# A change to a kernel

A Trainium2 kernel in raw Bass. Each change is traced through the code before it is run; then its result is given, and at the end why.

## The inputs

From the reference program:

~~~python
D_MODEL = 1024
BATCH = 1
SEQ = 512
DEPTH = 1
CHUNK = 64
D_CONV = 1024
CONV_WIDTH = 3
HEAD_DIM = 64
N_HEADS = 16
D_ATT = N_HEADS * HEAD_DIM
Q_BLOCK = 128
N_GROUPS = 4
EXPERTS_PER_GROUP = 8
N_EXPERTS = N_GROUPS * EXPERTS_PER_GROUP
TOP_K = 2
D_EXPERT = 512
MOE_BLOCK = 256
EPS = 1e-6
SPLITS = (D_CONV, D_CONV, D_CONV, D_ATT, D_ATT, D_ATT, N_HEADS, D_MODEL, D_MODEL)
D_IN_PROJ = sum(SPLITS)
DEPTH_2 = 2
RMS_EPS = 1e-6
M_HEADS = 4
M_HEAD_DIM = D_MODEL // 4
M_WIDTH = M_HEADS * M_HEAD_DIM
CONV_K = 4
P_GROUPS = 4
P_WINDOWS = (2, 4, 8, 16)
P_GROUP_DIM = D_MODEL // 4
P_WIDTH = P_GROUPS * P_GROUP_DIM
A_IN = 3 * M_WIDTH + 2 * M_HEADS + 2 * P_WIDTH
A_OUT_IN = M_WIDTH + P_WIDTH
C_HEADS = 8
QK_NOPE = 128
QK_ROPE = 64
QK_HEAD = QK_NOPE + QK_ROPE
V_HEAD = 128
Q_LORA = 384
KV_LORA = 256
C_WIDTH = C_HEADS * V_HEAD
C_IN = Q_LORA + KV_LORA + QK_ROPE + C_WIDTH
ROPE_THETA = 10000.0
N_A = (DEPTH_2 + 1) // 2
N_C = DEPTH_2 // 2
_drawn_inputs = setup_inputs
def setup_inputs(seed=0):
    out = dict(first_inputs(seed))
    for name, value in second_inputs(seed + 1).items():
        if name != "x":
            out[name + "_2"] = value
    return out
def setup_inputs(seed=0):
    import zlib
    import numpy as np
    out = dict(_drawn_inputs(seed))
    spreads = {}
    factors = {'conv_b': 3.604,
     'a_norm_g_2': 2.745,
     'a_conv_b_2': 4.515,
     'a_head_norm_g_2': 7.774,
     'a_skip_2': 8.0,
     'c_norm_g_2': 8.0,
     'c_q_norm_g_2': 8.0,
     'c_kv_norm_g_2': 8.0,
     'c_qn_g_2': 8.0,
     'c_kn_g_2': 8.0}
    for name, (base, spread) in spreads.items():
        noise = np.random.default_rng([zlib.crc32(name.encode()), seed]).standard_normal(out[name].shape)
        drawn = base * np.exp(spread * noise) if base else spread * noise
        out[name] = __import__('jax').numpy.asarray(drawn.astype(out[name].dtype))
    for name, factor in factors.items():
        out[name] = (out[name] * factor).astype(out[name].dtype)
    return out
~~~

## The kernel

This version passes the check below. Parts that the changes do not touch are left out, as marked.

~~~python
from contextlib import ExitStack
import numpy as np
import concourse.bass as bass
from concourse import mybir
F32 = mybir.dt.float32
F32R = mybir.dt.float32r
BF16 = mybir.dt.bfloat16
I32 = mybir.dt.int32
ALU = mybir.AluOpType
ACT = mybir.ActivationFunctionType
AX_X = mybir.AxisListType.X
P = 128
SEQ = 512
D = 1024
TT = SEQ // P
KC = D // P
# ... lines 17 to 25 left out
TOPK = 2
OVF = SEQ * TOPK // CAP - 1
# ... lines 28 to 36 left out
CIN = (QL + KVL + ROPE) // 2
HALF = ROPE // 2
LAST_KEYS = 10
C_SCALE = QKH ** -0.5
LO = 32
BASE = 16512
# ... lines 43 to 48 stand in the diff
C_ID, C_UP, C_ONE, C_CAUSAL, C_CAUSALT, C_BLOCK, C_IOTA, C_INVF, C_RCNT, C_BACK, C_ROW, C_SPARE, C_END = (
    0, 128, 256, 384, 512, 640, 768, 832, 864, 928, 936, 944, 945)
VECS = ["norm_mix_g", "conv_w0", "conv_w1", "conv_w2", "conv_b", "norm_ffn_g", "a_norm_g", "a_conv_w0",
        "a_conv_w1", "a_conv_w2", "a_conv_w3", "a_conv_b", "a_head_norm_g", "a_skip", "a_pool_scale", "c_norm_g"]
V_QN = len(VECS) * KC
V_KVN = V_QN + QL // P
# ... lines 55 to 62 left out
def constants():
# ... lines 64 to 73 left out
    rows = np.arange(TOPK)[:, None] * SEQ + np.arange(TT)[None, :] * P
    c[:, C_ROW:C_SPARE] = rows.reshape(-1)[None, :] + r[:, None] + 1
    c[:, C_SPARE] = TOPK * SEQ + r + 1
# ... lines 77 to 84 left out
def head_steps():
    n, steps, before = H1 * TT, [], ("qk", 0)
    after = {("qk", j): ("qk", j + 1) if j == 6 else ("gatt", j // 2) if j % 2 else ("v1", (j + 1) // 2) for j in range(1, 7)}
    after |= {("v1", s): ("qk", 2 * s + 1) for s in range(4)} | {("gatt", s): ("qk", 2 * s + 2) for s in range(3)}
    after |= {("qk", 6): ("v1", 3), ("v1", 3): ("qk", 7), ("qk", 7): ("gatt", 3), ("gatt", 3): ("att_out", 0)}
    for w in range(KC):
# ... lines 91 to 103 left out
        weight = [1 if key[0] == "v1" else 2 for key, _ in groups]
        place = [(sum(weight[:k + 1]) * len(items) - 1) // sum(weight) for k in range(len(groups))]
        for e, item in enumerate(items):
# ... lines 107 to 109 left out
            for key, _ in here:
# ... lines 111 to 124 left out
def outputs_in_order():
    o = [("hT", 0, j) for j in range(KC)]
# ... lines 127 to 130 left out
    for i, _, done, _, pt, out in head_steps():
# ... lines 132 to 136 left out
    o += [("h2T", 1, TT - 1), ("logits", 0), ("ranks", 0), ("table", 0), ("table", 1)]
    o += [("hT", 1, j) for j in range(KC)] + [("xm", j) for j in range(KC)]
# ... lines 139 to 164 left out
def banks_of(order):
    beside = {key for _, _, done, _, _, _ in head_steps() for key in done}
    used, place, turn, dense = [0] * 8, {}, 0, 0
    for key in order:
# ... lines 169 to 186 left out
        elif key[0] == "logits":
# ... lines 188 to 197 left out
def build_kernel(nc, t):
    with ExitStack() as ctx:
# ... lines 200 to 202 left out
            return at(name, list(shape), dt, A0 + i * BIG + extra)
        sems = {}
        def sem(name):
            if name not in sems:
                sems[name] = ctx.enter_context(nc.semaphore(name))
            return sems[name]
# ... lines 209 to 214 stand in the diff
        place = [MISC]
        def misc(name, shape, dt):
            size = int(np.prod(shape[1:])) * (2 if dt == BF16 else 4)
            x = at(name, shape, dt, place[0])
            place[0] += -(-size // 32) * 32
# ... lines 220 to 238 left out
        tok_w = misc("tok_w", [P, 2, TT], F32)
# ... lines 240 to 250 left out
        def temp(name, i, shape=(P, 512), dt=F32, extra=0):
            return at(name, list(shape), dt, T0 + i * 2048 + extra)
        ident = const[:, C_ID:C_UP]
        def vcol(name, j):
            i = VECS.index(name) * KC + j
            return vec[:, i:i + 1]
        x_tok = big("x_tok", 2, shape=(P, TT, D))
        hT_hi = [big("h1T_hi", 0, F32R), big("h2T_hi", 0, F32R), big("h3T_hi", 4, F32R)]
# ... lines 259 to 269 left out
        x1_tok = big("x1_tok", 6, shape=(P, TT, D))
# ... lines 271 to 290 left out
        junk2 = big("junk2", 5, shape=(P, D))
# ... lines 292 to 296 left out
        xT = temp("xT", 4, (P, KC, CAP))
        sg, hx = temp("sg", 6, (P, FC, CAP)), temp("hx", 6, (P, FC, CAP), extra=1024)
        hxs = temp("hxs", 7, (P, FC, 2 * CAP), F32R)
        y_low = temp("y_low", 8, (CAP, D))
        hxs_last = temp("hxs_last", 0, (P, FC, 2 * CAP), F32R)
        down_hi_last = big("down_hi_last", 3, F32R, (P, FC, D))
# ... lines 303 to 308 stand in the diff
        les2 = temp("les2", 2, (P, TT, EPG), extra=256)
        cand = temp("cand", 2, (P, TT, EPG), extra=512)
        one1 = temp("one1", 2, (P, TT, EPG), extra=768)
        one2 = temp("one2", 2, (P, TT, EPG), extra=1024)
        one_g = temp("one_g", 2, (P, TT, NG), extra=1280)
        cand_g = temp("cand_g", 2, (P, TT, NG), extra=1408)
        eg = temp("eg", 2, (P, TT, NG), extra=1536)
        wide = temp("wide", 3, (P, TT, NG, EPG))
        hot = temp("hot", 4, (P, TOPK, TT, NG, EPG))
        hots = temp("hots", 5, (P, TT, NG, EPG), BF16)
        novf, incl, first, ones_e = (temp(n, 5, (P, NE), extra=512 + 128 * i) for i, n in enumerate(("novf", "incl", "first", "ones_e")))
        hot_block = temp("hot_block", 6, (P, TOPK * TT, NBLK))
        hot_slot = temp("hot_slot", 7, (P, TOPK * TT, CAP))
# ... lines 322 to 325 left out
        starts_e = temp("starts_e", 9, (P, TOPK * TT, NE))
# ... lines 327 to 329 left out
        y1_tok, y2_tok = big("y1_tok", 0, shape=(P, TT, D)), big("y2_tok", 1, shape=(P, TT, D))
        x2g_tok = big("x2g_tok", 7, shape=(P, TT, D))
# ... lines 332 to 392 left out
        y_dram = nc.dram_tensor("y_dram", (TOPK * SEQ + CAP, D), F32).ap()
# ... lines 394 to 421 left out
        for _, here, _, _, _, _ in head_steps():
            for key, _ in here:
# ... lines 424 to 434 left out
        slices1 = len(slices)
# ... lines 436 to 464 left out
        def ring_view(ring, n):
            _, parts, cols = slices[n]
            return ring[n % RINGS][:, 0:parts * cols].rearrange("p (c n) -> p c n", c=parts)
# ... lines 468 to 481 left out
        def bank_of(key):
            return bank[place_of[key][0]]
        def open_bank(pe, key):
# ... lines 485 to 487 left out
            return bank[b]
        def until_made(eng, key):
            eng.wait_ge(results, order[key] + 1)
            return bank_of(key)
        def until_taken(eng, key):
            b, n = place_of[key]
            eng.wait_ge(drained[b], n + 1)
        def took(ins, key):
            return ins.then_inc(drained[place_of[key][0]], 1)
        def gains_of(n):
            key = next(k for k, m in slice_no.items() if m == n)
            return [vcol("c_norm_g", 4 * key[2] + c) for c in range(slices[n][1])]
        plan = head_steps()
        in_pieces = {slice_no[key] for _, _, _, now, _, _ in plan for key, _ in now}
        def splits_before(n):
            return sum(PIECES if m in in_pieces else 1 for m in range(n))
        def landings(n):
            return sum(16 * (len(slices[m][0]) if isinstance(slices[m][0], tuple) else 1) for m in range(n % RINGS, n + 1, RINGS))
# ... lines 506 to 508 left out
        w_landed = [sem(f"w_landed{r}") for r in range(RINGS)]
        w_hi_made, w_lo_made = sem("w_hi_made"), sem("w_lo_made")
        loaded = sem("loaded")
# ... lines 512 to 514 left out
        ssq_made, var_made, root_made, normed = sem("ssq_made"), sem("var_made"), sem("root_made"), sem("normed")
# ... lines 516 to 534 left out
        turned_of = lambda x: turned[:, :].rearrange("p (c n) -> p c n", c=KC)[:, :, half_rows(x)]
# ... lines 536 to 545 left out
        moe_first = order[("hT", 1, 0)]
        def moe_drained(b):
            return len([key for key, (at_, _) in place_of.items() if at_ == b and order[key] < moe_first])
        @block.sync
        def _(sp):
            def load_slice(n):
                src, _, _ = slices[n]
                if n >= RINGS and n not in range(slices1, slices1 + RINGS):
# ... lines 554 to 558 left out
                if isinstance(src, tuple):
                    for b, part in enumerate(src):
                        sp.dma_start(ring_view(raw, n)[:, :, b * P:(b + 1) * P], part).then_inc(w_landed[n % RINGS], 16)
                else:
                    sp.dma_start(ring_view(raw, n), src).then_inc(w_landed[n % RINGS], 16)
# ... lines 564 to 581 left out
            for n in range(slices1):
# ... lines 583 to 586 left out
                if n == slice_no[("mix_out", 0, 0)]:
                    until_taken(sp, ("OT1", KC - 1))
                    sp.dma_start(x1_tok[:, :, :], x_v).then_inc(x_back, 16)
# ... lines 590 to 600 left out
            sp.wait_ge(results, order[("logits", 0)] + 1)
# ... lines 602 to 606 left out
            sp.dma_start(gfin[:, :], t["norm_final_g"].unsqueeze(0).to_broadcast([P, D])).then_inc(gfin_loaded, 16)
# ... lines 608 to 621 left out
            load_slice(slices1)
            load_slice(slices1 + 1)
            sp.wait_ge(down_done, NE - 1)
            load_slice(slices1 + 2)
            count, expert_of = over_values(sp)
            with sp.If(count > 0):
                with sp.Fori(0, OVF) as i:
                    with sp.If(count > i):
                        sp.wait_ge(sem("ovf_free"), i + 1)
                        e = expert_of(i)
                        sp.dma_start(ring_gate[0][:, :, :], gate_src(e)).then_inc(sem("ovf_gate"), 16)
                        sp.dma_start(ring_up[0][:, :, :], up_src(e)).then_inc(sem("ovf_up"), 16)
# ... lines 634 to 642 stand in the diff
            first3 = slice_no[("w_out2", 0, 0)]
            for n in range(slices1 + RINGS, n_slices):
                load_slice(n)
                if n == first3:
                    until_taken(sp, ("zp", KC - 1))
                    sp.wait_ge(x3_stored, 16 * TT)
# ... lines 649 to 658 left out
        def _(pool):
            steps = [0]
            def step(ins):
                steps[0] += 1
                ins.then_inc(pool_step, 1)
                pool.wait_ge(pool_step, steps[0])
# ... lines 665 to 674 left out
            for p in range(2):
                step(nc.gpsimd.memset(ys[p][0:1, :], 0.0))
                pool.dma_start(y_dram[TOPK * SEQ + p:TOPK * SEQ + p + 1, :], ys[p][0:1, :]).then_inc(scattered, 16)
            pool.wait_ge(h2_stored, 16 * TT)
            pool.wait_ge(results, order[("logits", 0)] + 1)
# ... lines 680 to 683 left out
            def scatter(p):
                pool.indirect_dma_start(out=y_dram, out_offset=bass.IndirectOffsetOnAxis(ap=put_row[p][:, :], axis=0),
                                        in_=ys[p][:, :], in_offset=None,
                                        bounds_check=TOPK * SEQ - 1, oob_is_err=False).then_inc(scattered, 16)
# ... lines 688 to 720 left out
            count, _ = over_values(pool)
# ... lines 722 to 727 left out
            with pool.If(count > 0):
                with pool.Fori(0, OVF) as i:
                    with pool.If(count > i):
# ... lines 731 to 743 left out
                        pool.indirect_dma_start(out=y_dram, out_offset=bass.IndirectOffsetOnAxis(ap=put_row[0][:, :], axis=0),
                                                in_=ys[0][:, :], in_offset=None,
                                                bounds_check=TOPK * SEQ - 1, oob_is_err=False).then_inc(sem("ovf_out"), 16)
# ... lines 747 to 776 left out
        def _(act):
            steps, his, ssqs, roots, vars_ = [0], [0], [0], [0], [0]
            def step(ins):
                steps[0] += 1
                ins.then_inc(act_step, 1)
                act.wait_ge(act_step, steps[0])
            def copy(out, in_, scale=1.0):
                return nc.scalar.activation(out, in_, ACT.Copy, scale=scale)
            def split(n, end):
                if n >= end:
                    return
                act.wait_ge(w_landed[n % RINGS], landings(n))
                if first_gained <= n < end_gained:
                    for c, gain in enumerate(gains_of(n)):
                        ins = copy(ring_view(w_hi, n)[:, c, :], ring_view(raw, n)[:, c, :], gain)
                    ins.then_inc(w_hi_made, 1)
                else:
                    copy(ring_view(w_hi, n), ring_view(raw, n)).then_inc(w_hi_made, 1)
# ... lines 795 to 799 left out
            def evict_hi(key, hi, scale=1.0):
                src = until_made(act, key)
                copy(hi, src[:, :], scale).then_inc(hi_made, 1)
            def squares(src, out, col):
                if ssqs[0]:
                    act.wait_ge(ssq_made, ssqs[0])
                ssqs[0] += 1
                nc.scalar.activation(out, src, ACT.Square, accum_out=ssq[:, col:col + 1]).then_inc(ssq_made, 1)
# ... lines 808 to 811 left out
            nc.scalar.dma_start(const[:, :], t["consts"]).then_inc(loaded, 16)
            nc.scalar.dma_start(vec[:, :], t["vecs"]).then_inc(loaded, 16)
            nc.scalar.dma_start(pos_i[:, :], t["positions"]).then_inc(loaded, 16)
            act.wait_ge(sem("mark_set"), 1)
            step(nc.scalar.activation(mark[:, 3:4], mark[:, 5:6], ACT.Sqrt))
            for tt in range(TT):
                act.wait_ge(x_loaded[tt], 16)
                squares(x_tok[:, tt, :], junk0[:, :], tt)
            def right_scaled(r, dst, src, at_=0):
                act.wait_ge(sem(f"factors_made{r}"), 1)
                for tt in range(TT):
# ... lines 823 to 837 stand in the diff
                for a in range(2):
                    j = 2 * jj + a
                    src = until_made(act, ("cc", j))
                    if j >= 2:
                        act.wait_ge(z_made, j - 1)
                    took(copy(cc_t[j % 2][:, :], src[:, :]), ("cc", j))
                for k in range(3):
                    split(n + 2 + k, slices1)
            for s in range(4):
                for j in (2 * s, 2 * s + 1):
                    src = until_made(act, ("gconv", j))
                    took(nc.scalar.activation(mixT[:, j, :], src[:, :], ACT.Sigmoid), ("gconv", j))
                    if j == 2 * s:
                        split(slice_no[("gconv", s)] + 2, slices1)
            until_made(act, ("forget", 0))
            split(slice_no[("forget", 0)] + 2, slices1)
            for s in range(4):
                until_made(act, ("conv_out", 2 * s + 1))
                split(slice_no[("conv_out", s)] + 2, slices1)
# ... lines 857 to 860 left out
            def split_piece(n, q):
                if q == 0:
                    act.wait_ge(w_landed[n % RINGS], landings(n))
                copy(piece_view(w_hi, n, q), piece_view(raw, n, q)).then_inc(w_hi_made, 1)
# ... lines 865 to 881 left out
            split(slice_no[("v1", 0)] + 2, slices1)
            q1_high(0)
            k1_high(0)
            for i, _, done, now, pt, _ in plan:
                for key, q in now:
                    split_piece(slice_no[key], q)
                if i is not None:
# ... lines 889 to 894 left out
                    took(nc.scalar.activation(p_t[i % 4][:, 0:keys], bank_of(("S1", i))[:, 0:keys], ACT.Exp,
# ... lines 896 to 912 left out
            split(slice_no[("att_out", 1)], slices1)
            def attention(n_items, S, PT, O, p_buf, pT_buf, bias_made, scale, among):
                for step_ in range(n_items + LAG):
# ... lines 916 to 923 left out
                    if 0 <= i < n_items:
# ... lines 925 to 931 left out
                        took(nc.scalar.activation(p_buf[i % 4][:, 0:keys], bank_of((S, i))[:, 0:keys], ACT.Exp,
                                                  bias=b_, scale=s_, accum_out=row_sum[:, i % 8:i % 8 + 1]), (S, i))
            for j in range(KC):
                evict_hi(("OT1", j), o1T_hi[:, j, :])
# ... lines 936 to 938 left out
            for s in range(4):
                until_made(act, ("att_out", 2 * s + 1))
                split(slice_no[("att_out", s)] + 2, slices1)
            def mix_squares(n, tt):
                until_taken(act, ("mix_out", n, tt))
                squares(x1_tok[:, tt, 512 * n:512 * n + 512], sq_junk[:, :], tt * 2 + n)
# ... lines 945 to 947 left out
            split_wide("mix_out", 0, KC, slices1)
# ... lines 949 to 987 left out
            def silu(e):
                act.wait_ge(sums_done, each(e, 1, 1))
                nc.scalar.activation(sg[:, :, :], bank[1][:, 0:FC * CAP].rearrange("p (f c) -> p f c", f=FC), ACT.Silu)\
# ... lines 991 to 994 left out
            def gate_copy(e):
                act.wait_ge(gate_done, each(e, 1, 1))
                copy(g_sb[:, :], bank[2][:, :]).then_inc(gate_out, 1)
            def up_copy(e):
                act.wait_ge(up_done, each(e, 1, 1))
                copy(u_sb[:, :], bank[4][:, :]).then_inc(up_out, 1)
            def y_lows(e):
                act.wait_ge(down_done, each(e, 1, 1))
                copy(y_low[:, 0:512], bank[6][CAP:2 * CAP, :])
                copy(y_low[:, 512:1024], bank[7][CAP:2 * CAP, :]).then_inc(y_low_made, 1)
# ... lines 1005 to 1047 left out
            split(slices1, n_slices)
            act.wait_ge(down_done, NE)
            act.wait_ge(y_made, NE - 1)
            copy(y_low[:, 0:512], bank[3][CAP:2 * CAP, :])
            copy(y_low[:, 512:1024], bank[5][CAP:2 * CAP, :]).then_inc(y_low_made, 1)
            count, _ = over_values(act)
            with act.If(count > 0):
                with act.Fori(0, OVF) as i:
                    with act.If(count > i):
                        act.wait_ge(sem("ovf_gate_made"), i + 1)
                        nc.scalar.activation(sg[:, :, :], bank[2][:, 0:FC * CAP].rearrange("p (f c) -> p f c", f=FC),
                                             ACT.Silu).then_inc(sem("ovf_silu"), 1)
                        act.wait_ge(sem("ovf_y_made"), i + 1)
                        copy(ys[0][:, 0:512], bank[6][0:CAP, :])
# ... lines 1062 to 1071 stand in the diff
            for j in range(KC):
                evict_hi(("hT", 1, j), hT_hi[1][:, j, :], vcol("a_norm_g", j))
            split(slices1 + 1, n_slices)
            act.wait_ge(sem("r_fin_made"), 1)
            for tt in range(TT):
                copy(x1_tok[:, tt, :], x2g_tok[:, tt, :], r_fin[:, tt:tt + 1]).then_inc(sem("x3_made"), 1)
# ... lines 1078 to 1083 left out
            for j in range(KC):
                evict_hi(("xm", j), xmT_hi[:, j, :])
# ... lines 1086 to 1136 left out
            for tt in range(TT):
                for h in range(MH):
                    until_taken(act, ("num", h, tt))
                    squares(hm_tok[:, tt, h, :], hsq[:, :], tt * MH + h)
# ... lines 1141 to 1151 left out
            def hm_out(j):
# ... lines 1153 to 1155 left out
                took(copy(hy_t[j % 2][:, :], src[:, :], vcol("a_head_norm_g", j)), ("hmT", j))
# ... lines 1157 to 1190 left out
            def x4_squares(n, tt):
                until_taken(act, ("w_out2", n, tt))
                squares(x4_tok[:, tt, 512 * n:512 * n + 512], sq_junk2[:, :], tt * 2 + n)
            def x4T_high(h, tt):
                src = until_made(act, ("x4T", h, tt))
                copy(hT_hi[2][:, 4 * h:4 * h + 4, tt * P:(tt + 1) * P], src[:, :].rearrange("p (c n) -> p c n", c=4)).then_inc(hi_made, 1)
# ... lines 1197 to 1221 left out
            for tt in range(TT):
                squares(c_tok[:, tt, 0:QL], sq_junk[:, 0:QL], tt)
                squares(c_tok[:, tt, QL:QL + KVL], sq_junk[:, 0:KVL], TT + tt)
                squares(c_tok[:, tt, QL + KVL:], sq_junk[:, 0:ROPE], 2 * TT + tt)
# ... lines 1226 to 1230 left out
            for n in range(2):
# ... lines 1232 to 1236 left out
                if n == 0:
                    for j in range(5):
                        evict_hi(("cT", j), cT_hi[:, j, :], vec[:, V_QN + j:V_QN + j + 1])
            def turned(key, dst, gain=1.0):
                src = until_made(act, key)
                took(copy(dst, src[:, :], gain), key)
            def evict_k(s):
                turned(("knT", s, 0), knT[:, 2 * s, :], vec[:, V_KG:V_KG + 1])
                turned(("knT", s, 1), knT[:, 2 * s + 1, :], vec[:, V_KG:V_KG + 1])
                turned(("kpT", s), kpT[:, s, :])
# ... lines 1247 to 1269 left out
            for s in range(4):
# ... lines 1271 to 1294 left out
                turned(("qnT", s, 0), qnT[:, 2 * s, :], vec[:, V_QG:V_QG + 1])
                turned(("qnT", s, 1), qnT[:, 2 * s + 1, :], vec[:, V_QG:V_QG + 1])
                turned(("qpT", s), qpT[:, s, :])
# ... lines 1298 to 1301 left out
            for j in range(KC):
                evict_hi(("OT3", j), yT3_hi[:, j, :])
# ... lines 1304 to 1306 left out
        def _(pe):
# ... lines 1308 to 1311 left out
            def weights(n):
                pe.wait_ge(w_hi_made, splits_before(n + 1))
                pe.wait_ge(w_lo_made, splits_before(n + 1))
                return ring_view(w_hi, n), ring_view(w_lo, n)
# ... lines 1316 to 1338 left out
            def token_wide(name, n, cols, terms, ready=None, before={}, after=None, tile_ready=None, between={}):
                banks = [bank_of((name, n, tt)) for tt in range(TT)]
# ... lines 1341 to 1365 left out
            def narrow(key, xh, xl):
                w_both, _ = weights(slice_no[key])
# ... lines 1368 to 1370 left out
                    ins = pe.matmul(out[:, :], w_both[:, c, :], xl[:, c, :], start=False, stop=c == KC - 1)
                ins.then_inc(results, 1)
            def transposes(key, pieces):
                out = open_bank(pe, key)
                at_ = 0
                for src, n in pieces:
# ... lines 1377 to 1382 stand in the diff
                        pe.wait_ge(sem(f"left_scaled{r}"), TT)
                    if j == KC // 2:
                        pe.wait_ge(sem(f"right_scaled{r}"), TT)
                    transposes((*key, j), [(src[:, tt, j * P:(j + 1) * P], P) for tt in range(TT)])
            def all_taken(name, n, *rest):
                for j in range(n):
                    until_taken(pe, (name, *rest, j))
            def attention(n_items, S, PT, O, scores, p_buf, pT_buf, v_of, width, ahead):
                for i in range(n_items + LAG + 1):
# ... lines 1392 to 1397 left out
                    if 0 <= k < n_items:
                        out = open_bank(pe, (O, k))
                        until_taken(pe, (PT, k))
                        for b in range(k % TT + 1):
                            ins = pe.matmul(out[:, 0:width], pT_buf[k % 2][:, b, :], v_of(k, b), start=b == 0, stop=b == k % TT)
                        ins.then_inc(results, 1)
# ... lines 1404 to 1409 stand in the diff
                    feature_major(name, jj, lambda j, name=name: (name, j), hT_hi[0], hT_lo[0],
                                  chunk_taken("hT", 0) if name == "cc" else None)
            for s in range(4):
                feature_major("gconv", s, lambda j: ("gconv", j), hT_hi[0], hT_lo[0])
            narrow(("forget", 0), hT_hi[0], hT_lo[0])
            for s in range(4):
                feature_major("conv_out", s, lambda j: ("conv_out", j), yT_hi, yT_lo, chunk_taken("cb"))
            token_major("v1", 0, 256, hT_hi[0], hT_lo[0])
            def dense_group(key, g):
                wh, wl = weights(slice_no[slice_of(key)]) if g == 0 else (ring_view(r, slice_no[slice_of(key)]) for r in (w_hi, w_lo))
                out = open_bank(pe, key) if g == 0 else bank_of(key)
                c = g % KC
                if key[0] == "v1":
                    a = g // KC
                    tk = slice((2 * key[2] + a) * P, (2 * key[2] + a + 1) * P)
                    ins = parts3(out[:, a * 256:(a + 1) * 256], hT_hi[0][:, c, tk], hT_lo[0][:, c, tk], wh[:, c, :], wl[:, c, :],
                                 c == 0, c == KC - 1)
                else:
                    at_ = {"q1": 0, "k1": P, "gatt": key[1] % 2 * P}[key[0]]
                    ins = parts3(out[:, :], wh[:, c, at_:at_ + P], wl[:, c, at_:at_ + P], hT_hi[0][:, c, :], hT_lo[0][:, c, :],
# ... lines 1430 to 1437 left out
            for i, here, _, _, pt, o in plan:
# ... lines 1439 to 1470 left out
            def turn_x1(h, tt):
                until_taken(pe, ("mix_out", h, tt))
                transposes(("h2T", h, tt), [(x1_tok[:, tt, (4 * h + c) * P:(4 * h + c + 1) * P], P) for c in range(4)])
            def logits_of(tt):
                for h in range(2):
                    until_taken(pe, ("h2T", h, tt))
                out = open_bank(pe, ("logits", 0)) if tt == 0 else bank_of(("logits", 0))
# ... lines 1478 to 1503 left out
                ins = pe.matmul(out[:, TT * NE:(TT + 1) * NE], ones_b[:, :], hots[:, b, :, :].rearrange("p g e -> p (g e)"),
                                start=b == 0, stop=b == TT - 1)
            ins.then_inc(results, 1)
            pe.wait_ge(sem("slots_made"), 1)
            out = open_bank(pe, ("table", 0))
# ... lines 1509 to 1514 stand in the diff
                ins = pe.matmul(out[0:CAP, 0:NBLK - NE], hot_slot[:, q, :], hot_block[:, q, NE:], start=q == 0, stop=q == TOPK * TT - 1)
            ins.then_inc(results, 1)
            for b in range(8):
                pe.wait_ge(drained[b], moe_drained(b))
            def turn_pair(c):
                rows = xg[:, :].rearrange("t (p c) -> t c p", c=KC)
                return pe.transpose(turned[:, c * P:(c + 1) * P], rows[:, c, :], ident)
            def turn_rows(done):
                rows = xg[0:CAP, :].rearrange("t (p c) -> t c p", c=KC)
                for c in range(KC):
                    ins = pe.transpose(bank[0][:, c * CAP:(c + 1) * CAP], rows[:, c, :], ident[0:CAP, 0:CAP])
# ... lines 1526 to 1532 left out
            def down_product(w, x, done):
                for a in range(2):
                    for f in range(FC):
                        ins = pe.matmul(bank[6 + a][0:CAP, :], x[:, f, :], w[:, f, a * 512:(a + 1) * 512],
# ... lines 1537 to 1552 left out
            def gate_product(e, p):
                gate_waits(e, p)
                both_halves(bank[2], xs[p], gate_hi, gate_lo[p], ring_gate[p], e, gate_lo_made, gate_done)
# ... lines 1556 to 1559 left out
            def sum_of(k):
                src, f = (g_sb, u_sb)[k // FC], k % FC
                return pe.matmul(bank[1][:, k * CAP:(k + 1) * CAP], src[:, f * P:(f + 1) * P], twice[:, :], start=True, stop=True)
# ... lines 1563 to 1572 left out
            def gate_among(e, p, turn_next):
                gate_waits(e, p)
                for c in range(KC):
                    ins = row_product(bank[2], xs[p], gate_hi, gate_lo[p], ring_gate[p], c, e, gate_lo_made)
# ... lines 1577 to 1592 left out
            def down_both(e, p):
                pe.wait_ge(hx_lo_made, each(e, 1, 1))
                pe.wait_ge(y_made, each(e, 1))
                for f in range(FC):
                    if f % (FC // 2) == 0:
                        pe.wait_ge(down_lo_made, each(e, 2, 1 + f // (FC // 2)))
                    for w in (down_hi, down_lo[p]):
                        for a in range(2):
                            ins = pe.matmul(bank[6 + a][:, :], hxs[:, f, :], w[:, f, a * 512:(a + 1) * 512],
                                            start=f == 0 and w is down_hi, stop=f == FC - 1 and w is not down_hi)
                ins.then_inc(down_done, 1)
            def up_both(e, p):
                both_halves(bank[4], xs[p], up_hi, up_lo[p], ring_up[p], e, up_lo_made, up_done)
# ... lines 1606 to 1625 left out
            for f in range(FC):
                if f % (FC // 2) == 0:
                    pe.wait_ge(down_lo_made, 2 * (NE - 1) + 1 + f // (FC // 2))
                for w in (down_hi_last, down_lo_last):
                    for a in range(2):
                        ins = pe.matmul(bank[(3, 5)[a]][:, :], hxs_last[:, f, :], w[:, f, a * 512:(a + 1) * 512],
                                        start=f == 0 and w is down_hi_last, stop=f == FC - 1 and w is not down_hi_last)
            ins.then_inc(down_done, 1)
            count, _ = over_values(pe)
            with pe.If(count > 0):
                with pe.Fori(0, OVF) as i:
                    with pe.If(count > i):
# ... lines 1638 to 1640 left out
                        pe.wait_ge(sem("ovf_xt"), i + 1)
                        pe.wait_ge(sem("ovf_gate"), i * 16 + 16)
                        up_product(bank[2], ring_gate[0], xT, sem("ovf_gate_made"))
                        pe.wait_ge(sem("ovf_up"), i * 16 + 16)
                        up_product(bank[4], ring_up[0], xT, sem("ovf_up_made"))
                        pe.wait_ge(sem("ovf_hx"), i + 1)
# ... lines 1647 to 1652 stand in the diff
            narrow(("gates", 0), hT_hi[1], hT_lo[1])
            for n in range(2):
                token_wide("om", n, 512, [(hT_hi[1], hT_lo[1], 0), (hT_hi[1], hT_lo[1], 4)])
            all_taken("xm", KC)
            wh, wl = weights(slice_no[("v2", 0)])
            for h in range(MH):
# ... lines 1659 to 1679 left out
            for k, src in enumerate((g_i, g_e)):
                for tt in range(TT):
                    ins = pe.transpose(out[:, (k * TT + tt) * MH:(k * TT + tt + 1) * MH], src[:, tt * P:(tt + 1) * P],
                                       ident[0:MH, 0:MH])
# ... lines 1684 to 1713 left out
            for s in range(4):
# ... lines 1715 to 1718 left out
                feature_major("zm", s, lambda j: ("zm", j), hT_hi[1], hT_lo[1])
            for s in range(4):
                feature_major("xp", s, lambda j: ("xp", j), hT_hi[1], hT_lo[1])
            for s in range(4):
                feature_major("zp", s, lambda j: ("zp", j), hT_hi[1], hT_lo[1])
# ... lines 1724 to 1745 left out
            h3_terms = [(hT_hi[2], hT_lo[2], 0), (hT_hi[2], hT_lo[2], 4)]
# ... lines 1747 to 1810 left out
        def _(dve):
            steps, his, ssqs, norms = [0], [0], [0], [0]
            V = nc.vector
            def step(ins):
                steps[0] += 1
                ins.then_inc(dve_step, 1)
                dve.wait_ge(dve_step, steps[0])
            def split(n, end):
                if n >= end:
                    return
                dve.wait_ge(w_landed[n % RINGS], landings(n))
                dve.wait_ge(w_hi_made, splits_before(n + 1))
                if n in narrow_slices:
                    V.tensor_tensor(ring_view(w_hi, n)[:, :, P // 2:], ring_view(raw, n)[:, :, 0:P // 2],
                                    ring_view(w_hi, n)[:, :, 0:P // 2].bitcast(F32), ALU.subtract).then_inc(w_lo_made, 1)
                elif first_gained <= n < end_gained:
                    for c, gain in enumerate(gains_of(n)):
                        ins = V.scalar_tensor_tensor(out=ring_view(w_lo, n)[:, c, :], in0=ring_view(raw, n)[:, c, :], scalar=gain,
                                                     in1=ring_view(w_hi, n)[:, c, :].bitcast(F32), op0=ALU.mult, op1=ALU.subtract)
                    ins.then_inc(w_lo_made, 1)
                else:
                    V.tensor_tensor(ring_view(w_lo, n), ring_view(raw, n), ring_view(w_hi, n).bitcast(F32), ALU.subtract)\
                        .then_inc(w_lo_made, 1)
            def split_piece(n, q):
                dve.wait_ge(w_hi_made, splits_before(n) + q + 1)
                V.tensor_tensor(piece_view(w_lo, n, q), piece_view(raw, n, q), piece_view(w_hi, n, q).bitcast(F32), ALU.subtract)\
# ... lines 1837 to 1848 left out
            def rsqrt(n, width, waits, src=ssq, halved=False):
                ssqs[0] += waits
                if waits:
                    dve.wait_ge(ssq_made, ssqs[0])
# ... lines 1853 to 1875 left out
                    V.tensor_scalar(dst[:, tt, 0:D // 2], src[:, tt, 0:D // 2], rstd[:, at_ + tt:at_ + tt + 1], None, ALU.mult)\
                        .then_inc(sem(f"left_scaled{r}"), 1)
            def split_sum(val, hi, lo):
                step(V.tensor_copy(hi, val))
                return V.tensor_tensor(lo, val, hi.bitcast(F32), ALU.subtract)
            V.memset(mark[:, 5:6], 1.0).then_inc(sem("mark_set"), 1)
# ... lines 1882 to 1887 stand in the diff
            split(1, slices1)
            for jj in range(4):
                n = slice_no[("cc", jj)]
                split(n + 2, slices1)
                for j in (2 * jj, 2 * jj + 1):
                    z, acc = z_t[j % 2], acc_t[j % 2]
# ... lines 1894 to 1897 left out
                    step(V.tensor_scalar(acc[:, :], z[:, :], vcol("conv_w2", j), vcol("conv_b", j), ALU.mult, ALU.add))
                    step(V.scalar_tensor_tensor(out=acc[:, 1:], in0=z[:, 0:SEQ - 1], scalar=vcol("conv_w1", j), in1=acc[:, 1:],
                                                op0=ALU.mult, op1=ALU.add))
                    took(V.scalar_tensor_tensor(out=acc[:, 2:], in0=z[:, 0:SEQ - 2], scalar=vcol("conv_w0", j), in1=acc[:, 2:],
                                                op0=ALU.mult, op1=ALU.add), ("cu", j))
                    until_taken(dve, ("cu", j))
                split(n + 3, slices1)
# ... lines 1905 to 1909 left out
                split(n + 4, slices1)
            for s in range(4):
                until_made(dve, ("gconv", 2 * s))
                split(slice_no[("gconv", s)] + 2, slices1)
            def log_gate(src, low, x, ab, logs, one, bias, made, log_made):
                step(V.tensor_copy(x[:, :], low))
                step(V.scalar_tensor_tensor(out=x[:, :], in0=src, scalar=bias, in1=x[:, :], op0=ALU.add, op1=ALU.add))
                V.scalar_tensor_tensor(out=ab[:, :], in0=x[:, :], scalar=-1.0, in1=x[:, :], op0=ALU.mult, op1=ALU.max)\
                    .then_inc(made, 1)
# ... lines 1919 to 1926 left out
            split(slice_no[("forget", 0)] + 2, slices1)
            step(V.memset(neg[:, :].bitcast(F32), 0.0))
            step(V.memset(f_one[:, :], 1.0))
            step(V.tensor_tensor(var[:, :], ident[:, 0:H1], ident[:, LO:LO + H1], ALU.add))
            step(V.tensor_tensor(root[:, :], ident[:, 2 * LO:2 * LO + H1], ident[:, 3 * LO:3 * LO + H1], ALU.add))
            step(V.tensor_tensor(pick_r[:, :], var[:, :], root[:, :], ALU.add))
            for s in range(4):
# ... lines 1934 to 1941 left out
                split(slice_no[("conv_out", s)] + 2, slices1)
# ... lines 1943 to 1963 left out
            split(slice_no[("v1", 0)] + 2, slices1)
            q1_low(0)
            k1_low(0)
            for i, _, done, now, pt, o in plan:
# ... lines 1968 to 1992 left out
            split(slice_no[("att_out", 1)], slices1)
# ... lines 1994 to 2017 left out
            for s in range(4):
# ... lines 2019 to 2025 left out
                split(slice_no[("att_out", s)] + 2, slices1)
            dve.wait_ge(x_back, 16)
            def mix_add(n, tt):
                src = until_made(dve, ("mix_out", n, tt))
                xv = x1_tok[:, tt, 512 * n:512 * n + 512]
                took(V.tensor_tensor(xv, src[:, :], xv, ALU.add), ("mix_out", n, tt))
            def gained(n, tt):
                until_taken(dve, ("mix_out", n, tt))
                V.tensor_tensor(h2g[:, tt, 512 * n:512 * n + 512], x1_tok[:, tt, 512 * n:512 * n + 512],
                                g_ffn[:, 512 * n:512 * n + 512], ALU.mult).then_inc(sem("h2_gained"), 1)
            split_wide("mix_out", 0, KC, slices1)
# ... lines 2037 to 2054 left out
            src = until_made(dve, ("logits", 0))
            took(V.tensor_tensor(lg[:, :, :], src[:, 0:TT * 36].rearrange("p (t n) -> p t n", t=TT),
                                 rstd[:, 0:TT].unsqueeze(2).to_broadcast([P, TT, 36]), ALU.mult), ("logits", 0))
            until_taken(dve, ("logits", 0))
# ... lines 2059 to 2063 left out
            on_q = lambda a, n: a.unsqueeze(2).to_broadcast([P, TOPK * TT, n])
            over_q = lambda a, n: a.unsqueeze(1).to_broadcast([P, TOPK * TT, n])
# ... lines 2066 to 2094 left out
            wide2 = hot_slot[:, :, 0:NE].rearrange("p (k t) e -> p k t e", k=TOPK)
            V.tensor_scalar(counts[:, 8:], src[:, TT * NE:(TT + 1) * NE], -1.0, None, ALU.add)
            step(V.tensor_tensor(wide2, of_expert, src[:, 0:TT * NE].rearrange("p (t e) -> p t e", t=TT).unsqueeze(1)
                                 .to_broadcast([P, TOPK, TT, NE]), ALU.mult))
# ... lines 2099 to 2123 left out
            def gated(e):
                dve.wait_ge(silu_made, each(e, 1, 1))
                V.tensor_tensor(hx[:, :, :], sg[:, :, :], bank[1][:, FC * CAP:].rearrange("p (f c) -> p f c", f=FC), ALU.mult)\
# ... lines 2127 to 2130 left out
            def y_sum(e, p):
                dve.wait_ge(y_low_made, each(e, 1, 1))
                dve.wait_ge(scattered, each(e, 16, 16))
                for a in range(2):
                    ins = V.tensor_tensor(ys[p][:, a * 512:(a + 1) * 512], bank[6 + a][0:CAP, :], y_low[:, a * 512:(a + 1) * 512], ALU.add)
# ... lines 2136 to 2155 left out
            V.tensor_tensor(twice[:, :], ident[:, 0:CAP], ident[:, CAP:2 * CAP], ALU.add)
# ... lines 2157 to 2164 left out
            step(V.tensor_tensor(starts_e[:, :, :].rearrange("p (k t) e -> p k t e", k=TOPK), of_expert,
                                 first[:, :].unsqueeze(1).unsqueeze(1).to_broadcast([P, TOPK, TT, NE]), ALU.mult))
# ... lines 2167 to 2185 left out
            step(V.tensor_tensor(tok_w[:, 0, :], den, g_val, ALU.mult))
            step(V.tensor_tensor(tok_w[:, 1, :], tok_w[:, 0, :], e2, ALU.mult))
# ... lines 2188 to 2214 left out
            for a in range(2):
                ins = V.tensor_tensor(ys[1][:, a * 512:(a + 1) * 512], bank[(3, 5)[a]][0:CAP, :], y_low[:, a * 512:(a + 1) * 512], ALU.add)
            ins.then_inc(y_made, 1)
            count, _ = over_values(dve)
            with dve.If(count > 0):
                with dve.Fori(0, OVF) as i:
                    with dve.If(count > i):
                        dve.wait_ge(sem("ovf_turned"), i + 1)
                        V.tensor_copy(xT[:, :, :], bank[0][:, :].rearrange("p (c n) -> p c n", c=KC)).then_inc(sem("ovf_xt"), 1)
                        dve.wait_ge(sem("ovf_silu"), i + 1)
# ... lines 2225 to 2241 stand in the diff
            step(V.tensor_scalar(var[:, 0:TT], ssq[:, 0:TT], 1.0 / D, EPS, ALU.mult, ALU.add))
            step(V.tensor_scalar(ssum[:, 0:TT], ssq[:, TT:2 * TT], 1.0 / D, None, ALU.mult))
            norms[0] += 1
            V.scalar_tensor_tensor(out=var[:, TT:2 * TT], in0=var[:, 0:TT], scalar=EPS, in1=ssum[:, 0:TT],
                                   op0=ALU.mult, op1=ALU.add).then_inc(var_made, 1)
            newton_steps(2 * TT)
            left_scaled(1, x2n_tok, x2g_tok, TT)
            V.tensor_copy(r_fin[:, :], rstd[:, 0:TT]).then_inc(sem("r_fin_made"), 1)
            V.memset(mark[:, 2:3], 0.0).then_inc(sem("r_fin_made"), 1)
            for j in range(KC):
                evict_lo(("hT", 1, j), hT_hi[1][:, j, :], hT_lo[1][:, j, :], vcol("a_norm_g", j))
            split(slices1 + 1, n_slices)
            for s in range(4):
                for j in (2 * s, 2 * s + 1):
# ... lines 2256 to 2262 left out
                    step(V.tensor_scalar(cv[:, :], src[:, :], vcol("a_conv_w3", j), vcol("a_conv_b", j), ALU.mult, ALU.add))
                    for back in (1, 2, 3):
                        ins = V.scalar_tensor_tensor(out=cv[:, back:], in0=src[:, 0:SEQ - back], scalar=vcol(f"a_conv_w{3 - back}", j),
# ... lines 2266 to 2347 left out
            def ya(j):
# ... lines 2349 to 2352 left out
                step(V.scalar_tensor_tensor(out=hy[:, :], in0=hx_t[j % 2][:, :], scalar=vcol("a_skip", j), in1=hy[:, :],
# ... lines 2354 to 2400 left out
            for j in range(KC):
# ... lines 2402 to 2408 left out
                took(V.scalar_tensor_tensor(out=yb[:, :], in0=src[:, :], scalar=vcol("a_pool_scale", j), in1=zpT[:, j, :],
# ... lines 2410 to 2419 left out
            def x4T_low(h, tt):
# ... lines 2421 to 2424 left out
                took(V.tensor_tensor(hT_lo[2][:, 4 * h:4 * h + 4, at_], src[:, :].rearrange("p (c n) -> p c n", c=4),
                                     hT_hi[2][:, 4 * h:4 * h + 4, at_].bitcast(F32), ALU.subtract), ("x4T", h, tt))
# ... lines 2427 to 2565 left out
def kernel(**inputs):
# ... lines 2567 to 2571 left out
    vec_of = {
        "norm_mix_g": a["norm_mix_g"], "conv_b": a["conv_b"], "norm_ffn_g": a["norm_ffn_g"], "a_norm_g": a["a_norm_g_2"][0],
# ... lines 2574 to 2610 left out
~~~

## The check

Each version is built for the chip and then run in the instruction-level simulator with its race detector on. The run must end, and the outputs must be finite and agree with the reference within bounds. A version can fail by a data race, a semaphore race, a deadlock, NaN or inf, wrong values, a read of memory that it has not written, or a refusal by the build. The simulator fills memory that was never written with NaN and refuses most reads of bytes that still belong to an earlier tile.

## Change 1, to the kernel above

~~~diff
--- before.py
+++ after.py
@@ -43,6 +43,7 @@
 SLICE = 8192
 RINGS = 3
 BIG = 16384
+TILES2, TILE_ON_PE = (0, 2, 1, 3), 1
 A0 = BASE + 2 * RINGS * SLICE
 V2_PAD = 128
 MISC = A0 + 8 * BIG + V2_PAD
@@ -209,6 +210,7 @@
         turned = ctx.enter_context(nc.psum_tensor("turned", [P, 1024], F32))
         bank = [turned[:, 512 * (i // 3):512 * (i // 3) + 512] if i in (0, 3)
                 else ctx.enter_context(nc.psum_tensor(f"bank{i}", [P, 512], F32)) for i in range(8)]
+        x2_psum = turned
         raw = [at(f"w_raw{r}", [P, SLICE // 4], F32, BASE + r * SLICE) for r in range(RINGS)]
         w_lo = [at(f"w_lo{r}", [P, SLICE // 4], F32R, BASE + r * SLICE) for r in range(RINGS)]
         w_hi = [at(f"w_hi{r}", [P, SLICE // 4], F32R, BASE + (RINGS + r) * SLICE) for r in range(RINGS)]
@@ -303,6 +305,7 @@
         down_last = big("down_last", 4, shape=(P, FC, D))
         down_lo_last = big("down_lo_last", 4, F32R, (P, FC, D))
         gfin = temp("gfin", 10, (P, D))
+        w_diag = temp("w_diag", 1, (P, TOPK, P))
         w_router = temp("w_router", 0, (P, KC, 36))
         lg = temp("lg", 1, (P, TT, 36))
         les = temp("les", 2, (P, TT, EPG))
@@ -634,9 +637,9 @@
                         sp.dma_start(ring_down[0][:, :, :], down_src(e)).then_inc(sem("ovf_down"), 16)
             sp.wait_ge(moe_done, 1)
             y_v = y_dram[0:TOPK * SEQ, :].rearrange("(k t p) d -> k p t d", k=TOPK, p=P)
-            for tt in range(TT):
-                sp.dma_start(y1_tok[:, tt, :], y_v[0, :, tt, :]).then_inc(sem(f"y_loaded{tt}"), 16)
-                sp.dma_start(y2_tok[:, tt, :], y_v[1, :, tt, :]).then_inc(sem(f"y_loaded{tt}"), 16)
+            for tt in TILES2:
+                sp.dma_start(y1_tok[:, tt, :], y_v[0, :, tt, :]).then_inc(sem(f"y1_loaded{tt}"), 16)
+                sp.dma_start(y2_tok[:, tt, :], y_v[1, :, tt, :]).then_inc(sem(f"y2_loaded{tt}"), 16)
             for tt in range(TT):
                 sp.wait_ge(sem("x3_made"), tt + 1)
                 sp.dma_start(x3_dram[tt * P:(tt + 1) * P, :], x1_tok[:, tt, :]).then_inc(x3_stored, 16)
@@ -823,15 +826,16 @@
                     copy(dst[:, tt, D // 2:], src[:, tt, D // 2:], rstd[:, at_ + tt:at_ + tt + 1]).then_inc(sem(f"right_scaled{r}"), 1)
             take_root(TT)
             right_scaled(0, x_tok, x_tok)
-            split(0, slices1)
+            act.wait_ge(w_landed[0], landings(0))
+            copy(ring_view(w_hi, 0)[:, 0:KC // 2, :], ring_view(raw, 0)[:, 0:KC // 2, :]).then_inc(w_hi_made, 1)
             act.wait_ge(loaded, 48)
+            for j in range(KC):
+                evict_hi(("hT", 0, j), hT_hi[0][:, j, :], vcol("norm_mix_g", j))
             copy(id_b[:, :], ident).then_inc(const_made, 1)
             copy(causal_b[:, :], const[:, C_CAUSAL:C_CAUSALT]).then_inc(const_made, 1)
             copy(block_b[:, :], const[:, C_BLOCK:C_IOTA]).then_inc(const_made, 1)
             copy(up_b[:, :], const[:, C_UP:C_ONE]).then_inc(const_made, 1)
             copy(ones_b[:, :], const[:, C_ONE:C_CAUSAL]).then_inc(const_made, 1)
-            for j in range(KC):
-                evict_hi(("hT", 0, j), hT_hi[0][:, j, :], vcol("norm_mix_g", j))
             split(1, slices1)
             for jj in range(4):
                 n = slice_no[("cc", jj)]
@@ -1062,10 +1066,17 @@
                         copy(ys[0][:, 512:1024], bank[7][0:CAP, :]).then_inc(sem("ovf_ys"), 1)
             step(nc.scalar.activation(mark[:, 3:4], const[:, C_ONE:C_ONE + 1], ACT.Sqrt))
             act.wait_ge(moe_done, 1)
-            for tt in range(TT):
-                act.wait_ge(sem("x2_made"), 2 * tt + 1)
-                squares(x1_tok[:, tt, :], junk2[:, :], tt)
-                act.wait_ge(sem("x2_made"), 2 * tt + 2)
+            made = 0
+            for tt in TILES2:
+                if tt == TILE_ON_PE:
+                    act.wait_ge(sem("x2_summed"), 1)
+                    squares(x2_psum[:, :], junk2[:, :], tt)
+                else:
+                    made += 1
+                    act.wait_ge(sem("x2_made"), made)
+                    squares(x1_tok[:, tt, :], junk2[:, :], tt)
+                made += 1
+                act.wait_ge(sem("x2_made"), made)
                 squares(x2g_tok[:, tt, :], junk2[:, :], TT + tt)
             take_root(2 * TT)
             right_scaled(1, x2n_tok, x2g_tok, TT)
@@ -1377,6 +1388,9 @@
                     ins = pe.transpose(out[0:src.shape[-1], at_:at_ + n], src, ident)
                     at_ += n
                 ins.then_inc(results, 1)
+            def idle_turns(out, n):
+                for _ in range(n):
+                    pe.transpose(out[:, 0:P], ident, ident)
             def scaled_turn(r, key, src):
                 for j in range(KC):
                     if j == 0:
@@ -1404,6 +1418,9 @@
                     if i < n_items:
                         scores(i, open_bank(pe, (S, i))).then_inc(results, 1)
             pe.wait_ge(loaded, 48)
+            pe.wait_ge(loaded, 48)
+            pe.wait_ge(ssq_made, 2)
+            idle_turns(bank[7], 27)
             scaled_turn(0, ("hT", 0), x_tok)
             for jj in range(4):
                 for name in ("cc", "cu", "cb"):
@@ -1509,6 +1526,8 @@
             for q in range(TOPK * TT):
                 ins = pe.matmul(out[0:CAP, 0:NE], hot_slot[:, q, :], hot_block[:, q, 0:NE], start=q == 0, stop=q == TOPK * TT - 1)
             ins.then_inc(results, 1)
+            until_taken(pe, ("logits", 0))
+            idle_turns(bank_of(("logits", 0)), 26)
             pe.wait_ge(sem("slots_made"), 2)
             out = open_bank(pe, ("table", 1))
             for q in range(TOPK * TT):
@@ -1647,6 +1666,19 @@
                         pe.wait_ge(sem("ovf_down"), i * 16 + 16)
                         down_product(ring_down[0], hx, sem("ovf_y_made"))
             pe.wait_ge(moe_done, 1)
+            idle_turns(bank[6], 22)
+            for a in range(2):
+                pe.matmul(bank[3 * a][:, :], ident, x1_tok[:, TILE_ON_PE, a * 512:(a + 1) * 512], start=True, stop=False)
+            pe.wait_ge(sem("w_diag_made"), TOPK)
+            pe.wait_ge(sem(f"y1_loaded{TILE_ON_PE}"), 16)
+            for a in range(2):
+                pe.matmul(bank[3 * a][:, :], w_diag[:, 0, :], y1_tok[:, TILE_ON_PE, a * 512:(a + 1) * 512], start=False, stop=False)
+            pe.wait_ge(sem(f"y2_loaded{TILE_ON_PE}"), 16)
+            for a in range(2):
+                ins = pe.matmul(bank[3 * a][:, :], w_diag[:, 1, :], y2_tok[:, TILE_ON_PE, a * 512:(a + 1) * 512], start=False, stop=True)
+            ins.then_inc(sem("x2_summed"), 1)
+            pe.wait_ge(sem("x2_made"), 2 * TT - 2)
+            idle_turns(bank[6], 24)
             scaled_turn(1, ("hT", 1), x2n_tok)
             for s in range(4):
                 feature_major("xm", s, lambda j: ("xm", j), hT_hi[1], hT_lo[1], chunk_taken("hT", 1))
@@ -1882,6 +1914,8 @@
             rsqrt(TT, D, TT)
             left_scaled(0, x_tok, x_tok)
             dve.wait_ge(loaded, 48)
+            dve.wait_ge(w_landed[0], landings(0))
+            step(V.tensor_copy(ring_view(w_hi, 0)[:, KC // 2:, :], ring_view(raw, 0)[:, KC // 2:, :]))
             split(0, slices1)
             for j in range(KC):
                 evict_lo(("hT", 0, j), hT_hi[0][:, j, :], hT_lo[0][:, j, :], vcol("norm_mix_g", j))
@@ -2225,17 +2259,29 @@
                         dve.wait_ge(sem("ovf_up_made"), i + 1)
                         V.tensor_tensor(hx[:, :, :], sg[:, :, :], bank[4][:, 0:FC * CAP].rearrange("p (f c) -> p f c", f=FC), ALU.mult)\
                             .then_inc(sem("ovf_hx"), 1)
+            for q in range(TOPK):
+                V.tensor_scalar(w_diag[:, q, :], ident, tok_w[:, q, TILE_ON_PE:TILE_ON_PE + 1], None, ALU.mult)\
+                    .then_inc(sem("w_diag_made"), 1)
             dve.wait_ge(moe_done, 1)
             split(slices1, n_slices)
-            for tt in range(TT):
-                dve.wait_ge(sem(f"y_loaded{tt}"), 32)
+            made = 0
+            for tt in TILES2:
+                if tt == TILE_ON_PE:
+                    dve.wait_ge(sem("x2_summed"), 1)
+                    made += 1
+                    V.tensor_tensor(x2g_tok[:, tt, :], x2_psum[:, :], gfin[:, :], ALU.mult).then_inc(sem("x2_made"), 1)
+                    continue
+                dve.wait_ge(sem(f"y1_loaded{tt}"), 16)
                 step(V.scalar_tensor_tensor(out=x1_tok[:, tt, :], in0=y1_tok[:, tt, :], scalar=tok_w[:, 0, tt:tt + 1],
                                             in1=x1_tok[:, tt, :], op0=ALU.mult, op1=ALU.add))
+                dve.wait_ge(sem(f"y2_loaded{tt}"), 16)
+                made += 1
                 V.scalar_tensor_tensor(out=x1_tok[:, tt, :], in0=y2_tok[:, tt, :], scalar=tok_w[:, 1, tt:tt + 1],
                                        in1=x1_tok[:, tt, :], op0=ALU.mult, op1=ALU.add).then_inc(sem("x2_made"), 1)
-                if tt == 0:
+                if made == 1:
                     dve.wait_ge(gfin_loaded, 16)
-                dve.wait_ge(sem("x2_made"), 2 * tt + 1)
+                dve.wait_ge(sem("x2_made"), made)
+                made += 1
                 V.tensor_tensor(x2g_tok[:, tt, :], x1_tok[:, tt, :], gfin[:, :], ALU.mult).then_inc(sem("x2_made"), 1)
             ssqs[0] += 2 * TT
             dve.wait_ge(ssq_made, ssqs[0])
~~~

### Trace

1. Hunks in order.
 - Constants `TILES2 = (0, 2, 1, 3)` and `TILE_ON_PE = 1`.
 - `x2_psum = turned`, a [P,1024] F32 PSUM tensor.
 - `w_diag` at temp 1, [P,2,128] F32.
 - SP: y loads in TILES2 order, on `y1_loaded{tt}` and `y2_loaded{tt}`.
 - ACT start: only chunks 0..3 of slice 0 go to w_hi; the hT evictions move before the constant copies.
 - ACT second norm: squares in TILES2 order, tile 1 from `x2_psum`.
 - PE: `idle_turns` helper; calls on bank[7], on the logits bank, and twice on bank[6].
 - PE: six matmuls into bank[0] and bank[3], then `x2_summed`.
 - DVE: chunks 4..7 of slice 0 into w_hi; two `w_diag` writes; a new x2 loop.

2. Slice 0. ACT waits `w_landed[0]`, writes w_hi chunks 0..3 and raises `w_hi_made` to 1. DVE waits the same landing, writes chunks 4..7 inside `step`, which waits for completion, then `split(0)` waits `w_hi_made` 1 and writes w_lo, which lies over raw. Could w_lo overwrite raw under ACT's copy? `w_hi_made` rides on that copy, so the copy is finished. Could PE read w_hi chunks 4..7 early? `weights` waits both `w_hi_made` and `w_lo_made`, and `w_lo_made` follows DVE's completed copy. The halves are disjoint, and SBUF to SBUF F32R writes are ordinary on both engines.

3. Moved constant copies. `evict_hi` for hT needs `results` from PE, and PE's `scaled_turn` uses `ident` from const, which is guarded by `loaded` 48, not by `const_made`. The printed lines before the hT turns show no wait on `const_made`, so no cycle appears there. Other waiters on `const_made` are in unprinted lines.

4. First idle turns. PE waits `loaded` 48 and `ssq_made` 2; ACT raises `ssq_made` in its first two squares, which depend only on `x_loaded`. The 27 transposes write bank[7][:,0:128] in F32. No earlier output exists to be overwritten, and later PE writes to that bank follow in matmul program order.

5. Logits idle turns. `until_taken(pe, ("logits", 0))` waits for DVE's evacuation, so the logits are gone. Could ranks or table 0 share that bank? The placement lines of `banks_of` are left out; the separate `elif key[0] == "logits"` arm is printed without its body. This stays undecided and carries no finding.

6. `w_diag`. T0+2048, 1024 bytes, fits one 2048-byte temp. The printed neighbour there is `lg`, used long before. `hxs_last` at temp 0 holds FC·2·CAP·4 bytes; the temp spacing around `hxs` (temp 7, then `y_low` at 8) and the 128-row `CAP:2*CAP` use fit 2048, so it ends at temp 1. DVE writes both diagonals, each raising `w_diag_made`; PE waits TOPK = 2. `tok_w` was made by stepped DVE instructions. Any tenant of temp 1 in unprinted lines cannot be checked.

7. PE sum. After `moe_done` 1, the 22 turns write bank[6]. Its earlier readers in the expert phase (`y_lows`, `y_sum`, and the overflow copies to `ys`) feed the scatters; the line raising `moe_done` is not printed. The sum uses `bank[3 * a]`: a=0 is turned[:,0:512], a=1 is bank[3], turned[:,512:1024]. So `x2_psum[:, :]` is exactly the two banks. Each gets start on ident·x1, then diag0·y1, then diag1·y2 with stop. The first matmul clears its own bank only and covers all 512 columns, so accumulation is sound. Value: x1 + w0·y1 + w1·y2, all F32, equal to the DVE formula. y1 and y2 tile 1 are each waited to 16. `x2_summed` sits on the last matmul, and PE matmuls complete in order, so both banks are done at that point.

8. `x2_made` counts. DVE: tile 0 gives 1 and 2; tile 2 gives 3 and 4; tile 1 gives only 5; tile 3 gives 6 and 7. ACT: tile 0 waits 1, 2; tile 2 waits 3, 4; tile 1 keeps made at 4, waits `x2_summed`, then raises made to 5 and waits 5; tile 3 waits 6, 7. DVE's own waits are 1, 3 and 6. PE waits 2·4−2 = 6, which is reached. All increments come from DVE in order. `gfin_loaded` is waited when made is 1, in the first tile. `ssq_made` still gets 2·TT increments. No deadlock shows.

9. Who reads `x2_psum`, and in what order? ACT:
 `act.wait_ge(sem("x2_summed"), 1)` then `squares(x2_psum[:, :], junk2[:, :], tt)`.
 DVE:
 `dve.wait_ge(sem("x2_summed"), 1)` then `V.tensor_tensor(x2g_tok[:, tt, :], x2_psum[:, :], gfin[:, :], ALU.mult)`.
 Question: does anything put one before the other? `squares` first waits `ssq_made` for its own earlier squares, five by then counting from this phase's start (the four of tiles 0 and 2 done): ACT only. It does not wait for `x2_made` 5 until after it has issued the PSUM read. DVE, before its read, waits on `x2_summed` and nothing from ACT; its `ssq_made` wait comes after the whole loop. So once `x2_summed` reaches 1 both may start, each streaming 1024 columns of the same two banks on all 128 partitions.

10. Correction to step 9: the squares completed before tile 1 in this phase number four, not five; the conclusion does not change, as those are ACT's own. Does a pair of reads matter? The Trainium skill's PSUM page says ScalarE read with VectorE read on one bank and quadrant raises `PSUM_COLLISION`, with colliding readers mostly getting wrong data, and that the hardware neither arbitrates nor stalls. The printed older code keeps such a pair apart: `gated` waits `silu_made` before reading bank[1]. Here no such wait exists. ACT's start may lag if its tile 2 squares are still running, but nothing forces the streams apart: each takes about a microsecond, and PE's sum waits for y2 of tile 1, so both engines may well be parked on the same semaphore.

11. After the sum. PE's 24 turns write bank[6] only, and `scaled_turn` later waits `left_scaled1`, made after DVE's `ssq_made` wait, so PE does not overwrite `x2_psum` under either reader. ACT's later write of x1_tok tile 1 follows `x2_summed`, so PE's read of it is finished. VectorE takes just one PSUM input there, which is legal.

12. Weighing. Slice 0, the counters and the accumulation close. The unordered ACT and DVE reads of banks 0 and 3 are met on the printed lines whenever the two engines overlap after `x2_summed`. The uncertainty is whether the check counts two reads as a bank conflict. The forecast is a PSUM bank conflict at tile 1 of the second norm.

Verdict before the run: it fails with a data race (chance of passing: 33 in 100).

### Result

The version failed with a data race.

~~~text
PsumBankConflict: PSUM bank conflict (core 0): Activation READ(turned) and the earlier DVE READ(turned) both use PSUM bank 0, partitions 0-31, and nothing orders them: the earlier instruction is DVE instruction #942 and engine Activation is only synchronized with DVE instructions through #941.
Prior Instruction I-12519 : DVE TensorTensor wait:S[x2_summed]>=1 out=[dt.float32@x2g_tok_209_set+1024:[[4096, 128], [1, 1024]]] in=[dt.float32@turned_set:[[1024, 128], [1, 1024]], dt.float32@gfin_175_set:[[1024, 128], [1, 1024]]] op=AluOpType.mult  update:S[x2_made]++1
Current Instruction I-1951 : ACT Activation wait:S[ssq_made]>=16 out=[dt.float32@junk2_157_set:[[1024, 128], [1, 1024]], dt.float32@ssq_66_set+1:[[16, 128], [1, 1]]] in=[dt.float32@turned_set:[[1024, 128], [1, 1024]], 0, 1, 0] func=ActivationFunctionType.Square  update:S[ssq_made]++1
~~~

## Trying a fix

Steps 9 and 10 found it: in bank 0, partitions 0-31, DVE #942 is the `x2g_tok` product and ACT's read is the tile 1 square. ACT's order with DVE ends at #941. ACT must count the fifth `x2_made`, #942's own increment, before that square.

~~~diff
--- before.py
+++ after.py
@@ -1071,4 +1071,5 @@
                 if tt == TILE_ON_PE:
                     act.wait_ge(sem("x2_summed"), 1)
+                    act.wait_ge(sem("x2_made"), made + 1)
                     squares(x2_psum[:, :], junk2[:, :], tt)
                 else:
~~~

At tile 1 `made` is 4, so ACT waits for 5, which rides on DVE's read of both banks. DVE needs only `x2_summed` for it and waits on `ssq_made` after its loop, so no cycle arises. The later wait for 5 merely repeats, and no count or address moves. A fault hidden in code the run had not yet reached remains the main risk. Chance of passing: 88 in 100.

The patched version passed the check.

The run confirms the wait for 5: with it the patched version passed, though it was not run on a chip. The patch cures the fault, since ACT's square of `x2_psum` now starts after DVE's product has completed. It gives up the overlap of those two reads on tile 1 and keeps the rest of the change. The kept `x2_summed` wait is implied through DVE. The change's other hunks passed together with it, and none was tested alone.

## Why change 1 failed

The rule comes from the Trainium skill's PSUM page: two different engines may not access one bank × quadrant at the same time, reads against reads included. Before the change `squares` and DVE's `gfin` product both read `x1_tok`, which lies in SBUF, so two unordered readers broke no bank rule.

A chip would meet the fault when the two streams overlap: the page measured status 1004 and mostly wrong data for colliding readers.

The trace in hindsight. Steps 9 and 10 decided it, and their deciding claim holds: no wait separates the two reads.

Step 4 is false in "depend only on `x_loaded`": ACT also runs `act.wait_ge(sem("mark_set"), 1)`, raised by DVE's memset of `mark[:, 5:6]`, and a `Sqrt` step before its squares. The conclusion stands, since on the printed lines neither depends on PE. Step 9's "five by then" is false, and step 10 puts it right as four in this phase. The 16 in the message counts ACT's squares from the start of the kernel.

The result settles step 12's doubt: the check does count two reads as a bank conflict. Steps 3, 5, 6 and 7 left points to unprinted lines (`const_made` waiters, `banks_of`, tenants of temp 1, what raises `moe_done`); the patched version shares those lines and passed.

To carry over. When a change moves data into PSUM, list every access by engine, bank and quadrant. For any two accesses by different engines to one bank and quadrant, reads included, find a wait, direct or through other waits, that starts one after the other has completed; a shared wait on the producer does not order two readers.
